# A change to a kernel

A Trainium2 kernel in raw Bass. Each change is traced through the code before it is run; then its result is given, and at the end why.

## The inputs

From the reference program:

~~~python
D_MODEL = 1024
BATCH = 1
SEQ = 256
DEPTH = 1
EPS = 1e-5
NEG_INF = -1e30
A_HEADS = 8
A_HEAD_DIM = 64
A_WIDTH = A_HEADS * A_HEAD_DIM
A_PATTERNS = ((128, 1), (512, 4), (2048, 16))
A_QBLOCK = 64
B_HEADS = 8
B_NOPE = 64
B_ROPE = 32
B_V = 64
B_WIDTH = B_HEADS * B_V
Q_LORA = 256
KV_LORA = 128
ROPE_THETA = 10000.0
B_QBLOCK = 128
OFF_QA = 0
OFF_KA = OFF_QA + A_WIDTH
OFF_VA = OFF_KA + A_WIDTH
OFF_CQ = OFF_VA + A_WIDTH
OFF_CKV = OFF_CQ + Q_LORA
OFF_KR = OFF_CKV + KV_LORA
OFF_GA = OFF_KR + B_ROPE
OFF_GB = OFF_GA + D_MODEL
IN_COLS = OFF_GB + D_MODEL
N_EXPERTS = 32
TOP_K = 4
D_EXPERT = D_MODEL
SWIGLU_LIMIT = 7.0
SWIGLU_ALPHA = 1.702
MOE_BLOCK = 256
kernel_name = "hybrid_dilated_mla_moe_encoder"
_drawn_inputs = setup_inputs
def setup_inputs(seed: int = 0) -> dict:
    key = jax.random.key(seed)
    ks = jax.random.split(key, 20)
    n = jax.random.normal
    f = jnp.float32
    return {
        "x": n(ks[0], (BATCH, SEQ, D_MODEL), f),
        "norm1_g": 1.0 + 0.02 * n(ks[1], (DEPTH, D_MODEL), f),
        "w_in": n(ks[2], (DEPTH, D_MODEL, IN_COLS), f) * D_MODEL ** -0.5,
        "q_a_norm_g": 1.0 + 0.02 * n(ks[3], (DEPTH, Q_LORA), f),
        "kv_a_norm_g": 1.0 + 0.02 * n(ks[4], (DEPTH, KV_LORA), f),
        "w_uq": n(ks[5], (DEPTH, Q_LORA, B_HEADS, B_NOPE + B_ROPE), f) * Q_LORA ** -0.5,
        "w_uk": n(ks[6], (DEPTH, KV_LORA, B_HEADS, B_NOPE), f) * KV_LORA ** -0.5,
        "w_uv": n(ks[7], (DEPTH, KV_LORA, B_HEADS, B_V), f) * KV_LORA ** -0.5,
        "w_a_out": n(ks[8], (DEPTH, A_WIDTH, D_MODEL), f) * A_WIDTH ** -0.5,
        "w_b_out": n(ks[9], (DEPTH, B_WIDTH, D_MODEL), f) * B_WIDTH ** -0.5,
        "w_o": n(ks[10], (DEPTH, D_MODEL, D_MODEL), f) * D_MODEL ** -0.5,
        "norm2_g": 1.0 + 0.02 * n(ks[11], (DEPTH, D_MODEL), f),
        "w_router": n(ks[12], (DEPTH, D_MODEL, N_EXPERTS), f) * D_MODEL ** -0.5,
        "b_router": 0.01 * n(ks[13], (DEPTH, N_EXPERTS), f),
        "w_gate_up": n(ks[14], (DEPTH, N_EXPERTS, D_MODEL, 2 * D_EXPERT), f) * D_MODEL ** -0.5,
        "b_gate_up": 0.02 * n(ks[15], (DEPTH, N_EXPERTS, 2 * D_EXPERT), f),
        "w_down": n(ks[16], (DEPTH, N_EXPERTS, D_EXPERT, D_MODEL), f) * D_EXPERT ** -0.5,
        "b_down": 0.02 * n(ks[17], (DEPTH, N_EXPERTS, D_MODEL), f),
        "final_g": 1.0 + 0.02 * n(ks[18], (D_MODEL,), f),
    }
def setup_inputs(seed=0):
    import zlib
    import numpy as np
    out = dict(_drawn_inputs(seed))
    spreads = {}
    factors = {'q_a_norm_g': 8.0,
     'kv_a_norm_g': 5.21,
     'b_gate_up': 5.153,
     'b_down': 24.136,
     'final_g': 24.584,
     'norm2_g': 3.252,
     'b_router': 4.075}
    for name, (base, spread) in spreads.items():
        noise = np.random.default_rng([zlib.crc32(name.encode()), seed]).standard_normal(out[name].shape)
        drawn = base * np.exp(spread * noise) if base else spread * noise
        out[name] = __import__('jax').numpy.asarray(drawn.astype(out[name].dtype))
    for name, factor in factors.items():
        out[name] = (out[name] * factor).astype(out[name].dtype)
    return out
~~~

## The kernel

This version passes the check below. Parts that the changes do not touch are left out, as marked.

~~~python
import math
from contextlib import ExitStack
import numpy as np
import concourse.bass as bass
from concourse import mybir
F32 = mybir.dt.float32
I32 = mybir.dt.int32
ALU = mybir.AluOpType
ACT = mybir.ActivationFunctionType
AX_X = mybir.AxisListType.X
P = 128
D = 1024
SEQ = 256
TT = SEQ // P
KT = D // P
EPS = 1e-5
HEADS = 8
HD = 64
AW = HEADS * HD
NOPE, ROPE = 64, 32
QK_B = NOPE + ROPE
Q_RANK, KV_RANK = 256, 128
LATENT = Q_RANK + KV_RANK + ROPE
OFF_LATENT = 3 * AW
OFF_GATES = OFF_LATENT + LATENT
SCALE_A = HD ** -0.5
SCALE_B = QK_B ** -0.5
PATTERNS = ((128, 1), (512, 4), (2048, 16))
NEG = -1e30
BIG = 3e38
E = 32
TOP = 4
F = D
LIMIT, ALPHA = 7.0, 1.702
CAP = 64
ROUNDS = SEQ // CAP
BANK = 512
WARM_UP = 2
SLOT = 2048
RING = 16
FRONT = [("latent", 2), ("qk", 4), ("v", 2), ("uq", 1), ("uk", 1), ("uv", 1), ("gates", 8), ("out", 4), ("wo", 4)]
FIRST = {}
for _name, _n in FRONT:
    FIRST[_name] = sum(n for _, n in FRONT[:len(FIRST)])
N_FRONT = sum(n for _, n in FRONT)
UP_SLOTS = KT
DOWN_SLOTS = KT // 2
PER_EXPERT = UP_SLOTS + DOWN_SLOTS
SPARE = 2
UNROLL = RING // math.gcd(RING, PER_EXPERT)
TURNS = UNROLL * PER_EXPERT // RING
def constants():
    p = np.arange(P)
    ident = np.eye(P)
# ... lines 55 to 61 left out
    slots = np.tile(np.concatenate([slot, none, none, slot]), (P, 1))
    before = (p[:, None] < p[None, :]).astype(np.float32)
    ones = np.ones((P, P))
    fold = np.tile(np.eye(E), (P // E, 1))
# ... lines 66 to 76 left out
def build(nc, x, norm1_g, w_in, q_a_norm_g, kv_a_norm_g, w_uq, w_uk, w_uv, w_a_out, w_b_out, w_o,
# ... lines 78 to 80 left out
    fixed_width = place["dist"][0]
    with ExitStack() as ctx:
        def sb(name, shape, dt=F32):
            return ctx.enter_context(nc.sbuf_tensor(name, shape, dt))
        def sem(name):
            return ctx.enter_context(nc.semaphore(name))
        ring = sb("ring", [P, RING, SLOT])
        xrow = sb("xrow", [P, TT, D])
        const = sb("const", [P, fixed_width])
# ... lines 90 to 96 left out
        sums = sb("sums", [P, 16])
# ... lines 98 to 109 left out
        arena = {n: sb(f"area_{n}", [P, w]) for n, w in areas.items()}
        def view(area, at, *shape):
            n = int(np.prod(shape))
            v = arena[area][:, at:at + n]
            if len(shape) == 2:
                v = v.rearrange("p (a b) -> p a b", a=shape[0])
            if len(shape) == 3:
                v = v.rearrange("p (a b c) -> p a b c", a=shape[0], b=shape[1])
            return v
# ... lines 119 to 147 left out
        y_e = view("s", 1024, BANK)
# ... lines 149 to 152 left out
        gatedT = view("o", 1024, 2, 4, P)
# ... lines 154 to 156 left out
        def cst(name):
            a, n = place[name]
            return const[:, a:a + n]
        ident = cst("ident")
        cos2 = cst("cos").rearrange("p (t n) -> p t n", t=TT)
        sin2 = cst("sin").rearrange("p (t n) -> p t n", t=TT)
        slots, before, ones, fold = (cst(n) for n in ("slots", "before", "ones", "fold"))
        spare = ((view("a", 3072, D), view("s", 0, D)), (xrow[:, 0, :], xrow[:, 1, :]))
        ps = ctx.enter_context(nc.psum_tensor("ps", [P, 8, BANK], F32))
        GATE, UP, Y, MIX = 4, 5, 6, 7
        s_g1, s_g2c = sem("g1_loaded"), sem("g2_col_loaded")
        s_x, s_const, s_tab, s_small, s_mid = (sem("x_loaded0"), sem("x_loaded1")), sem("const_loaded"), sem("table_loaded"), sem("small_loaded"), sem("mid_loaded")
        s_xagain = sem("x_again")
        s_bias, s_gf = sem("bias_loaded"), sem("final_g_loaded")
        spared, opened = (sem("spare_loaded0"), sem("spare_loaded1")), sem("sums_opened")
        loaded = [sem(f"slot_loaded{s}") for s in range(RING)]
        freed = sem("ring_freed")
        squares, power, ms = sem("squares"), sem("power"), sem("mean_squares")
        xs_ready, hT_ps, hT_v, hT_a = sem("xs_ready"), sem("hT_ps"), sem("hT_vector"), sem("hT_scalar")
        zeroed, cleared = sem("zeroed"), sem("cleared")
        lat_sq, cn_ready, kr_ready = sem("latent_squares"), sem("cn_ready"), sem("kr_ready")
# ... lines 178 to 181 left out
        roped, pool_step = sem("roped"), sem("pool_step")
# ... lines 183 to 199 left out
        act_ready, actT_done, actT_ready, y_ready = (sem(n) for n in ("act_ready", "actT_done", "actT_ready", "y_ready"))
        first_rows = sem("first_rows")
        clamped2, raised, scattered = sem("clamped_up"), sem("raised"), sem("scattered")
# ... lines 203 to 215 left out
        def slot(n, *shape):
            v = ring[:, n % RING, 0:int(np.prod(shape))]
            if len(shape) == 2:
                v = v.rearrange("p (a b) -> p a b", a=shape[0])
            return v
        def place_of(n, first):
            r = n if first and n < N_FRONT + RING else n - SPARE
            return r % RING, r // RING + 1
        def through(name):
            return FIRST[name] + dict(FRONT)[name]
        block = ctx.enter_context(nc.Block())
        @block.sync
        def _(sp):
# ... lines 229 to 251 left out
            for n, (dst, src) in enumerate(front):
                if n >= RING:
                    sp.wait_ge(freed, n - RING + 1)
                sp.dma_start(dst, src).then_inc(loaded[n % RING], 16)
            def expert_load(i, n, out_to=None):
                u, j = divmod(n - N_FRONT, PER_EXPERT)
                if j < UP_SLOTS:
                    src = up_rows[:, bass.ds(i * (UNROLL * KT) + (u * KT + j), 1), :]
                else:
                    src = down_rows[:, bass.ds(i * (UNROLL * KT) + (u * KT + 2 * (j - UP_SLOTS)), 2), :]
                if out_to is None:
                    at = place_of(n, isinstance(i, int))[0]
                    dst = ring[:, at:at + 1, :] if j < UP_SLOTS else slot(at, 2, D)
                    sp.dma_start(dst, src).then_inc(loaded[at], 16)
                else:
                    for part, dst in enumerate(out_to):
                        sp.dma_start(dst, src[:, 0, part * D:(part + 1) * D]).then_inc(spared[n % 2], 16)
            for n in range(N_FRONT, N_FRONT + UNROLL * PER_EXPERT):
                if n < N_FRONT + RING:
                    sp.wait_ge(freed, n - RING + 1)
                    expert_load(0, n)
                elif n < N_FRONT + RING + SPARE:
                    if n == N_FRONT + RING + 1:
                        sp.wait_ge(opened, 1)
                    expert_load(0, n, spare[n - N_FRONT - RING])
                else:
                    sp.wait_ge(freed, n - RING + 1 - (SPARE if n < N_FRONT + RING + SPARE + RING - SPARE else 0))
                    expert_load(0, n)
            sp.wait_ge(freed, N_FRONT + RING + SPARE)
            sp.dma_start(gf[:, :], final_g.rearrange("(a d) -> a d", a=1).to_broadcast([P, D])).then_inc(s_gf, 16)
            with sp.Fori(1, E // UNROLL) as i:
                for n in range(N_FRONT, N_FRONT + UNROLL * PER_EXPERT):
                    sp.wait_ge(freed, i * (UNROLL * PER_EXPERT) + (n - RING + 1))
                    expert_load(i, n)
            sp.wait_ge(freed, N_FRONT + E * PER_EXPERT)
            sp.wait_ge(over_ready, 1)
            any_over = sp.value_load(over[0:1, ROUNDS * E:ROUNDS * E + 1])
            with sp.If(any_over > 0):
                done = sp.alloc_register("over_done_sp")
                sp.reg_mov(done, 0)
                with sp.Fori(1, ROUNDS) as r:
                    with sp.Fori(0, E) as e:
                        need = sp.value_load(over[0:1, bass.ds(r * E + e, 1)])
                        with sp.If(need > 0):
                            k = sp.snap(done)
                            row = sp.snap(e * KT)
                            sp.reg_add(done, done, 1)
                            sp.wait_ge(scattered, k + 1)
                            for j in range(UP_SLOTS):
                                sp.dma_start(ring[:, j:j + 1, :], up_rows[:, bass.ds(row + j, 1), :]).then_inc(v_loaded, 16)
# ... lines 302 to 307 left out
        def _(pool):
            pool.memset(eps[:, :], -0.5).then_inc(zeroed, 1)
            pool.wait_ge(zeroed, 1)
            for t in range(TT):
                pool.wait_ge(ms, t + 1)
                pool.tensor_tensor(sums[:, 2 + t:3 + t], sums[:, 2 + t:3 + t], eps[:, 0:1], ALU.pow).then_inc(power, 1)
            pool.wait_ge(hT_ps, 4)
            pool.memset(qmT, 0.0).then_inc(cleared, 1)
            pool.wait_ge(ms, 3)
            pool.tensor_tensor(sums[:, 8:12], sums[:, 8:12], eps[:, 0:4], ALU.pow).then_inc(power, 1)
            steps = 0
            def turn(rows, a, b, heads):
                nonlocal steps
                half = ROPE // 2
                if heads:
                    c, s = (t.unsqueeze(2).to_broadcast([P, TT, HEADS, ROPE]) for t in (cos2, sin2))
                else:
                    c, s = cos2, sin2
                pool.tensor_tensor(a, rows, c, ALU.mult).then_inc(pool_step, 1)
                pool.tensor_tensor(b, rows, s, ALU.mult).then_inc(pool_step, 1)
                steps += 2
                pool.wait_ge(pool_step, steps)
                if heads:
                    pool.tensor_tensor(rows[:, :, :, 0:half], a[:, :, :, 0:half], b[:, :, :, half:ROPE], ALU.add)
                    return pool.tensor_tensor(rows[:, :, :, half:ROPE], a[:, :, :, half:ROPE], b[:, :, :, 0:half], ALU.add)
                pool.tensor_tensor(rows[:, :, 0:half], a[:, :, 0:half], b[:, :, half:ROPE], ALU.add)
                return pool.tensor_tensor(rows[:, :, half:ROPE], a[:, :, half:ROPE], b[:, :, 0:half], ALU.add)
            pool.wait_ge(kr_ready, 1)
            turn(kr, kr_c[:, :, :], kr_b[:, :, :], False).then_inc(pool_step, 1)
            steps += 1
            pool.wait_ge(pool_step, steps)
            pool.tensor_copy(kcat[:, :, :, NOPE:QK_B], kr.unsqueeze(2).to_broadcast([P, TT, HEADS, ROPE])).then_inc(roped, 1)
            pool.wait_ge(s_tab, 16)
            for k in range(HEADS):
                if k >= 2:
                    pool.wait_ge(max_ready, k - 1)
                pool.tensor_scalar(bias_a[:, k % 2, :], dist, -2.0 ** (-8.0 * (k + 1) / HEADS), None, ALU.mult).then_inc(pool_step, 1)
                steps += 1
                pool.wait_ge(pool_step, steps)
                pool.tensor_tensor(bias_a[:, k % 2, :], bias_a[:, k % 2, :], log_count, ALU.add).then_inc(biased, 1)
            pool.wait_ge(qb_ready, 2)
            turn(qb.rearrange("p t (h e) -> p t h e", h=HEADS)[:, :, :, NOPE:QK_B], rope_a, rope_b, True).then_inc(roped, 1)
            pool.wait_ge(s_done, 2 * HEADS)
            pool.memset(up_bias, 0.0).then_inc(cleared, 1)
            pool.wait_ge(pv_done, HEADS)
            pool.memset(y_e, 0.0).then_inc(cleared, 1)
            pool.memset(routing[:, :, :], 0.0).then_inc(moe_zero, 1)
            pool.memset(logits[:, :, E:E + TOP], BIG).then_inc(moe_zero, 1)
            pool.memset(strike[:, :, TOP:8], BIG).then_inc(moe_zero, 1)
            for n in range(2 * TT):
                t = n % TT
                pool.wait_ge(ms, 4 + n)
                pool.tensor_tensor(sums[:, 2 + t:3 + t], sums[:, 2 + t:3 + t], eps[:, 0:1], ALU.pow).then_inc(power, 1)
                if n == TT - 1:
                    pool.memset(gated[:, 1], 0.0).then_inc(moe_zero, 1)
        @block.scalar
        def _(act):
            nc.scalar.dma_start(const[:, :], table[:, 0:fixed_width]).then_inc(s_const, 16)
            for t in range(TT):
                act.wait_ge(s_x[t], 16)
                act.activation(arena["h"][:, t * D:(t + 1) * D], xrow[:, t, :], ACT.Square, accum_out=sums[:, t:t + 1]).then_inc(squares, 1)
            act.wait_ge(s_g1, 16)
            act.wait_ge(squares, TT)
            for j in (2, 3):
                act.wait_ge(hT_ps, j + 1)
                for k in range(2):
                    last = act.activation(hT[:, 2 * j + k, :], ps[:, j, k * SEQ:(k + 1) * SEQ], ACT.Copy,
                                          scale=g1[:, 2 * j + k:2 * j + k + 1])
                last.then_inc(hT_a, 1)
            with nc.allow_non_contiguous_dma(reason="norm weights as columns, 1.4k words"):
                act.dma_start(gq[:, :], q_a_norm_g[0].rearrange("(k p) -> p k", p=P)).then_inc(s_small, 16)
                act.dma_start(gkv[:, :], kv_a_norm_g[0].rearrange("(k p) -> p k", p=P)).then_inc(s_small, 16)
                act.dma_start(g2_col[:, :], norm2_g[0].rearrange("(k p) -> p k", p=P)).then_inc(s_g2c, 16)
            act.dma_start(arena["t"][:, :], table[:, fixed_width:table_width]).then_inc(s_tab, 16)
            act.dma_start(router_w[:, :, :], w_router[0].rearrange("(k p) e -> p k e", p=P)).then_inc(s_mid, 16)
            act.dma_start(router_b[:, :], b_router[0:1, :].to_broadcast([P, E])).then_inc(s_mid, 16)
            for t in range(TT):
                act.wait_ge(freed, through("latent"))
                act.activation(cn[:, t, 0:Q_RANK], ps[:, 4 + t, 0:Q_RANK], ACT.Square, accum_out=sums[:, 4 + t:5 + t])
                act.activation(cn[:, t, Q_RANK:], ps[:, 4 + t, Q_RANK:Q_RANK + KV_RANK], ACT.Square,
                               accum_out=sums[:, 6 + t:7 + t]).then_inc(lat_sq, 1)
            act.wait_ge(freed, through("qk"))
            act.wait_ge(hT_ps, 4)
            for j in range(2):
                last = act.activation(kT[:, 2 * j:2 * j + 2, :], ps[:, 2 + j, :].rearrange("p (a b) -> p a b", a=2), ACT.Copy)
            last.then_inc(k_ready, 1)
            def exps(k):
                act.wait_ge(max_ready, k + 1)
                for t in range(TT):
                    src, scale = (probs[:, k % 2, t, :], 1.0) if k < HEADS else (ps[:, k % 2, t * SEQ:(t + 1) * SEQ], SCALE_B)
                    last = act.activation(probs[:, k % 2, t, :], src, ACT.Exp, bias=soft[:, k % 2, t:t + 1], scale=scale,
                                          accum_out=soft[:, k % 2, 2 + t:3 + t])
                last.then_inc(exp_done, 1)
            def take_probsT(k):
                act.wait_ge(pT_ps, k + 1)
                act.activation(probsT[:, k % 2], ps[:, 2 + k % 2, :].rearrange("p (a b) -> p a b", a=TT), ACT.Copy).then_inc(pT_ready, 1)
            exps(0)
            exps(1)
            act.wait_ge(freed, through("v"))
            for t in range(TT):
                last = act.activation(va[:, t, :], ps[:, 6 + t, :], ACT.Copy)
# ... lines 409 to 463 left out
            def take_mix(dst):
                return act.activation(dst, ps[:, MIX, :], ACT.Copy)
# ... lines 466 to 486 left out
            with act.If(any_over > 0):
                done = act.alloc_register("over_done_act")
                act.reg_mov(done, 0)
                with act.Fori(1, ROUNDS) as r:
                    with act.Fori(0, E) as e:
                        need = act.value_load(over[0:1, bass.ds(r * E + e, 1)])
                        with act.If(need > 0):
# ... lines 494 to 500 left out
                            act.wait_ge(v_cl, k + 1)
                            act.activation(sig, gate_c, ACT.Sigmoid, scale=ALPHA).then_inc(v_sig, 1)
                            act.wait_ge(v_yd, k + 1)
                            act.activation(y_e, ps[:, Y, :], ACT.Copy).then_inc(v_y, 1)
                            act.wait_ge(scattered, k + 2)
                            act.reg_add(done, done, 1)
                        act.nop()
                act.nop()
            for t in range(TT):
                act.wait_ge((first_rows, scattered)[t], 1)
                for n in range(2):
                    act.activation(h2[:, t, n * BANK:(n + 1) * BANK], ps[:, 2 * t + n, :], ACT.Square, scale=D ** -0.5,
                                   accum_out=sums[:, 4 + 2 * t + n:5 + 2 * t + n]).then_inc(fin_sq, 1)
            for m in range(2 * TT):
                t, a = m // 2, m % 2 * BANK
                act.wait_ge(fin_ready, m + 1)
                act.dma_start(out_rows[:, t:t + 1, a:a + BANK], xrow[:, t:t + 1, a:a + BANK]).then_inc(s_out, 16)
            act.wait_ge(s_out, 16 * 2 * TT)
        @block.vector
        def _(dve):
            step = [0]
            def step_wait():
                dve.wait_ge(dve_step, step[0])
            def stepped(ins):
                ins.then_inc(dve_step, 1)
                step[0] += 1
            for t in range(TT):
                dve.wait_ge(squares, t + 1)
                dve.tensor_scalar(sums[:, 2 + t:3 + t], sums[:, t:t + 1], 1.0 / D, EPS, ALU.mult, ALU.add).then_inc(ms, 1)
                dve.wait_ge(power, t + 1)
                dve.tensor_scalar(xs[:, t, :], xrow[:, t, :], sums[:, 2 + t:3 + t], None, ALU.mult).then_inc(xs_ready, 1)
            dve.wait_ge(s_g1, 16)
            for j in (0, 1):
                dve.wait_ge(hT_ps, j + 1)
                dve.tensor_tensor(hT[:, 2 * j:2 * j + 2, :], ps[:, j, :].rearrange("p (a b) -> p a b", a=2),
                                  g1[:, 2 * j:2 * j + 2].unsqueeze(2).to_broadcast([P, 2, SEQ]), ALU.mult).then_inc(hT_v, 1)
            dve.wait_ge(lat_sq, TT)
            stepped(dve.tensor_scalar(sums[:, 8:10], sums[:, 4:6], 1.0 / Q_RANK, EPS, ALU.mult, ALU.add))
            dve.tensor_scalar(sums[:, 10:12], sums[:, 6:8], 1.0 / KV_RANK, EPS, ALU.mult, ALU.add).then_inc(ms, 1)
            for t in range(TT):
                last = dve.tensor_copy(kr[:, t, :], ps[:, 4 + t, Q_RANK + KV_RANK:LATENT])
# ... lines 542 to 546 left out
            last.then_inc(cn_ready, 1)
            dve.wait_ge(freed, through("qk"))
            dve.wait_ge(cleared, 1)
            for j in range(2):
# ... lines 551 to 553 left out
            last.then_inc(q_ready, 1)
            dve.wait_ge(s_small, 32)
            dve.wait_ge(cT_ps, 1)
            dve.tensor_tensor(cT[:, 0:2, :], ps[:, 4, :].rearrange("p (a b) -> p a b", a=2),
# ... lines 558 to 572 left out
            def norms(k):
                b = k % 2
                dve.wait_ge(exp_done, k + 1)
                stepped(dve.reciprocal(soft[:, b, 4:6], soft[:, b, 2:4]))
                step_wait()
                for t in range(TT):
                    last = dve.tensor_scalar(probs[:, b, t, :], probs[:, b, t, :], soft[:, b, 4 + t:5 + t], None, ALU.mult)
                last.then_inc(probs_ready, 1)
            def take_o(p):
                dve.wait_ge(pv_done, p + 1)
                dve.tensor_copy(oT[:, p, :], ps[:, 4 + p % 2, 0:SEQ]).then_inc(o_ready, 1)
            def take_gates(g):
                dve.wait_ge(freed, FIRST["gates"] + g + 1)
                dve.tensor_copy(gateT[:, 2 * g:2 * g + 2, :], ps[:, 6 + g % 2, :].rearrange("p (a b) -> p a b", a=2)).then_inc(gz_ready, 1)
# ... lines 587 to 601 left out
            take_gates(0)
            dve.wait_ge(s_mid, 32)
            dve.wait_ge(s_g2c, 16)
            dve.tensor_tensor(router_w[:, :, :], router_w[:, :, :], g2_col[:, :].unsqueeze(2).to_broadcast([P, KT, E]), ALU.mult).then_inc(router_ready, 1)
            for k in range(HEADS, 2 * HEADS):
                if k + 2 < 2 * HEADS:
# ... lines 608 to 614 left out
            for d in range(KT):
                dve.wait_ge(ab_done, d + 1)
                dve.wait_ge(gates_on, d % 4 + 1)
                stepped(dve.tensor_tensor(gateT[:, d:d + KT + 1:KT, :], gateT[:, d:d + KT + 1:KT, :],
                                          ps[:, d % 4, :].rearrange("p (a b) -> p a b", a=2), ALU.mult))
                step_wait()
                dve.tensor_tensor(gateT[:, d, :], gateT[:, d, :], gateT[:, KT + d, :], ALU.add).then_inc(merged, 1)
            dve.wait_ge(s_xagain, 16)
            dve.wait_ge(s_bias, 32)
            dve.wait_ge(moe_zero, 3)
            counts = ps[:, GATE, P:P + (TT + 1) * E]
            def residual(t, n):
                dve.wait_ge(*((wo_done, 1), (wo_done, 1), (wo_done, 2), (freed, through("wo")))[2 * t + n])
                dve.tensor_tensor(xrow[:, t, n * BANK:(n + 1) * BANK], xrow[:, t, n * BANK:(n + 1) * BANK], ps[:, 4 + 2 * t + n, :],
                                  ALU.add).then_inc(x2_ready, 1)
            def take_x2T(t):
                dve.wait_ge(x2T_ps, 2 * t + 1)
                dve.tensor_copy(x2T[:, 0:4, t * P:(t + 1) * P], ps[:, 2 * t, :].rearrange("p (a b) -> p a b", a=4)).then_inc(x2T_v, 1)
            def mean_square(t):
                return dve.scalar_tensor_tensor(out=sums[:, 2 + t:3 + t], in0=sums[:, 4 + 2 * t:5 + 2 * t], scalar=EPS,
                                                in1=sums[:, 5 + 2 * t:6 + 2 * t], op0=ALU.add, op1=ALU.add)
            def choose(t):
# ... lines 637 to 640 left out
                stepped(dve.scalar_tensor_tensor(out=logits[:, t, 0:E], in0=ps[:, 5, t * E:(t + 1) * E], scalar=sums[:, 2 + t:3 + t],
                                                 in1=router_b[:, :], op0=ALU.mult, op1=ALU.add))
                step_wait()
                stepped(dve.max(best[:, t, :], logits[:, t, 0:E]))
                step_wait()
                stepped(dve.tensor_copy(strike[:, t, 0:TOP], best[:, t, 0:TOP]))
                dve.tensor_scalar(sums[:, 12 + t:13 + t], best[:, t, 0:1], -1.0, None, ALU.mult).then_inc(top_ready, 1)
                step_wait()
                stepped(dve.match_replace(struck[:, t, :], strike[:, t, :], logits[:, t, :], -BIG))
                step_wait()
                dve.tensor_scalar(chosen[:, t, :], struck[:, t, 0:E], -BIG, None, ALU.is_equal).then_inc(chosen_ready, 1)
            def normed(t, n):
                a = n * BANK
                dve.scalar_tensor_tensor(out=h2[:, t, a:a + BANK], in0=xrow[:, t, a:a + BANK], scalar=sums[:, 2 + t:3 + t], in1=g2[:, a:a + BANK],
                                         op0=ALU.mult, op1=ALU.mult).then_inc(h2_ready, 1)
# ... lines 656 to 675 left out
            def build_places(r):
                return dve.tensor_scalar(places[:, :, r * E:(r + 1) * E], struck[:, :, 0:E], -float(1 + CAP * r), None, ALU.add)
            def build_picks(b, je):
                for t in range(TT):
                    last = dve.tensor_scalar(pick[:, b, t, :], slots[:, 0:CAP], places[:, t, bass.ds(je, 1)], None, ALU.is_equal)
                return last
            def build_gated(b, e, je):
                for t in range(TT):
                    dve.tensor_scalar(gated[:, b, t, :], slots, places[:, t, bass.ds(je, 1)], routing[:, t, bass.ds(e, 1)],
                                      ALU.is_equal, ALU.mult)
                return dve.tensor_copy(expert_row[:, b, :], ident[:, bass.ds(e, 1)].to_broadcast([P, CAP]))
            def clamp_gate():
                return dve.tensor_scalar(gate_c, ps[:, GATE, :], LIMIT, None, ALU.min)
            def clamp_up():
                return dve.tensor_scalar(up_c, ps[:, UP, :], LIMIT, -LIMIT, ALU.min, ALU.max)
# ... lines 691 to 740 left out
            with dve.If(any_over > 0):
# ... lines 742 to 744 left out
                with dve.Fori(1, ROUNDS) as r:
                    with dve.Fori(0, E) as e:
                        need = dve.value_load(over[0:1, bass.ds(r * E + e, 1)])
                        with dve.If(need > 0):
# ... lines 749 to 759 left out
                            dve.wait_ge(v_sig, k + 1)
                            dve.tensor_tensor(act_v, up_c, sig, ALU.mult).then_inc(v_act, 1)
                            dve.wait_ge(v_aTd, k + 1)
                            dve.tensor_copy(actT, ps[:, MIX, :]).then_inc(v_aT, 1)
                            dve.wait_ge(scattered, k + 2)
                            dve.reg_add(done, done, 1)
                        dve.nop()
                dve.nop()
            def last_norm(t, n):
                dve.wait_ge(power, 6 + t)
                dve.scalar_tensor_tensor(out=xrow[:, t, n * BANK:(n + 1) * BANK], in0=ps[:, 2 * t + n, :], scalar=sums[:, 2 + t:3 + t],
                                         in1=gf[:, n * BANK:(n + 1) * BANK], op0=ALU.mult, op1=ALU.mult).then_inc(fin_ready, 1)
            dve.wait_ge(s_gf, 16)
            dve.wait_ge(fin_sq, 2)
            mean_square(0).then_inc(ms, 1)
            last_norm(0, 0)
            last_norm(0, 1)
            dve.wait_ge(fin_sq, 4)
            mean_square(1).then_inc(ms, 1)
            last_norm(1, 0)
            last_norm(1, 1)
        @block.tensor
        def _(pe):
            def arrived(n):
                pe.wait_ge(loaded[n % RING], 16 * (n // RING + 1))
            pe.wait_ge(s_const, 16)
            for n in range(WARM_UP):
                pe.matmul(ps[:, 7, 0:SEQ], ident, const[:, 0:SEQ], start=True, stop=True)
            for t in range(TT):
                pe.wait_ge(xs_ready, t + 1)
                for k in range(KT):
                    last = pe.transpose(ps[:, k // 2, k % 2 * SEQ + t * P:k % 2 * SEQ + (t + 1) * P], xs[:, t, k * P:(k + 1) * P], ident)
                    if t == TT - 1 and k % 2:
                        last.then_inc(hT_ps, 1)
            for k in range(KT):
# ... lines 795 to 801 left out
                if k == 3:
                    last.then_inc(freed, 1)
            last.then_inc(freed, 1)
            for k in range(KT):
                if k % 2 == 0:
# ... lines 807 to 819 left out
            def scores(k):
                for t in range(TT):
                    if k < HEADS:
                        q, key = qmT[:, k, t * P:(t + 1) * P], kT[:, k // 2, :]
                    else:
                        q, key = qTb[0:QK_B, k - HEADS, t * P:(t + 1) * P], kTb[0:QK_B, k - HEADS, :]
                    last = pe.matmul(ps[:, k % 2, t * SEQ:(t + 1) * SEQ], q, key, start=True, stop=True)
                last.then_inc(s_done, 1)
            def turn_probs(k):
                pe.wait_ge(probs_ready, k + 1)
                if k >= 2:
                    pe.wait_ge(pT_ready, k - 1)
                for c in range(TT):
                    for t in range(TT):
                        last = pe.transpose(ps[:, 2 + k % 2, c * SEQ + t * P:c * SEQ + (t + 1) * P], probs[:, k % 2, t, c * P:(c + 1) * P], ident)
                last.then_inc(pT_ps, 1)
            def attend(p):
                pe.wait_ge(pT_ready, 2 * p + 2)
                if p >= 2:
                    pe.wait_ge(o_ready, p - 1)
                v = va if p < HEADS // 2 else vb
                for c in range(TT):
                    for o in range(2):
                        h = (2 * p + o) % HEADS
                        last = pe.matmul(ps[o * HD:(o + 1) * HD, 4 + p % 2, 0:SEQ], v[:, c, h * HD:(h + 1) * HD], probsT[:, o, c, :],
                                         start=c == 0, stop=c == TT - 1)
                last.then_inc(pv_done, 1)
# ... lines 847 to 896 left out
            def gates(g):
                n = FIRST["gates"] + g
                arrived(n)
                if g >= 2:
                    pe.wait_ge(gz_ready, g - 1)
                w = slot(n, KT, 2 * P)
                for c in range(2):
                    for k in range(KT):
                        last = pe.matmul(ps[:, 6 + g % 2, c * SEQ:(c + 1) * SEQ], w[:, k, c * P:(c + 1) * P], hT[:, k, :], start=k == 0, stop=k == KT - 1)
                last.then_inc(freed, 1)
# ... lines 907 to 913 left out
            def mix_out(d, m):
                w = slot(FIRST["out"] + d // 4 * 2 + m, 4, BANK)
                for c in range(4):
                    last = pe.matmul(ps[:, d % 4, m * SEQ:(m + 1) * SEQ], w[:, c, d % 4 * P:(d % 4 + 1) * P], oT[:, 4 * m + c, :],
                                     start=c == 0, stop=c == 3)
                return last
# ... lines 920 to 945 left out
            def turn_rows(t, j):
                pe.wait_ge(x2_ready, 2 * t + j + 1)
                for k in range(4):
                    a = (4 * j + k) * P
                    last = pe.transpose(ps[:, 2 * t + j, k * P:(k + 1) * P], xrow[:, t, a:a + P], ident)
                last.then_inc(x2T_ps, 1)
            def route(t, j):
                pe.wait_ge((x2T_v, x2T_a)[j], t + 1)
                for q in range(4):
                    k = 4 * j + q
                    last = pe.matmul(ps[q * E:(q + 1) * E, 4, 0:P], router_w[:, k, :], x2T[:, k, t * P:(t + 1) * P], start=j == 0, stop=j == 1)
                if j == 1:
                    last.then_inc(part_done, 1)
            def add_parts(t):
                pe.wait_ge(part_ready, t + 1)
                pe.matmul(ps[:, 5, t * E:(t + 1) * E], part_rows[:, t, :], fold, start=True, stop=True).then_inc(logit_done, 1)
            def open_sums(t, n):
                return pe.matmul(ps[:, 2 * t + n, :], ident, xrow[:, t, n * BANK:(n + 1) * BANK], start=True, stop=False, skip_group_check=True)
            def project(t, k, n):
                w = slot(FIRST["wo"] + k // 2, 2, D)
                return pe.matmul(ps[:, 4 + 2 * t + n, :], gateT[:, k, t * P:(t + 1) * P], w[:, k % 2, n * BANK:(n + 1) * BANK],
                                 start=k == 0, stop=k == KT - 1)
            for k in range(KT):
# ... lines 969 to 971 left out
                for n in range(2):
                    last = project(0, k, n)
                if k == 0:
                    last.then_inc(freed, 1)
            last.then_inc(wo_done, 1)
            pe.wait_ge(router_ready, 1)
            for k in range(KT):
                last = project(1, k, 0)
                if k == 3:
                    turn_rows(0, 0)
                    turn_rows(0, 1)
                if k == 5:
                    route(0, 0)
# ... lines 985 to 987 left out
            for k in range(KT):
                last = project(1, k, 1)
                if k % 2:
                    last.then_inc(freed, 1)
                if k == 3:
                    turn_rows(1, 0)
# ... lines 994 to 1008 left out
            def gather(b, first=False):
                for t in range(TT):
                    if first:
                        pe.wait_ge(h2_ready, 2 * t + 2)
                    for n in range(2):
                        last = pe.matmul(ps[n * CAP:(n + 1) * CAP, MIX, :], pick[:, b, t, :], h2[:, t, n * BANK:(n + 1) * BANK],
                                         start=t == 0, stop=t == TT - 1)
                return last
            def turn(rows):
                for c in range(4):
                    last = pe.transpose(ps[:, MIX, c * P:(c + 1) * P], rows[:, c * P:(c + 1) * P], ident)
                return last
            def turn_gated(b, bank=MIX):
                for n in range(2):
                    for t in range(TT):
                        last = pe.transpose(ps[:, bank, (2 * n + t) * P:(2 * n + t + 1) * P], gated[:, b, t, n * P:(n + 1) * P], ident)
                return last
            def lhs(rows, k):
                a = k % 4 * P + k // 4 * CAP
                return rows[:, a:a + CAP]
            def halves(at):
                return ring[:, at, 0:F], ring[:, at, F:2 * F]
            def up_tile(b, k, w, up_sem):
                for bank in (UP, GATE):
                    for n in range(2):
                        last = pe.matmul(ps[n * CAP:(n + 1) * CAP, bank, :], lhs(xT_e[:, b], k), w[bank - GATE][:, n * BANK:(n + 1) * BANK],
                                         start=k == 0, stop=k == KT - 1, skip_group_check=True)
                    if bank == UP and k == KT - 1:
                        last.then_inc(up_sem, 1)
                return last
            def up_biases(b):
                for bank in (GATE, UP):
                    for n in range(2):
                        a = (bank - GATE) * F + n * BANK
                        pe.matmul(ps[n * CAP:(n + 1) * CAP, bank, :], expert_row[:, b, :], up_bias[:, a:a + BANK],
                                         start=False, stop=False, skip_group_check=True)
            def down_tile(k, w):
                for n in range(2):
                    last = pe.matmul(ps[n * CAP:(n + 1) * CAP, Y, :], lhs(actT, k), w[:, n * BANK:(n + 1) * BANK],
                                     start=k == 0, stop=k == KT - 1, skip_group_check=True)
                return last
            def scatter(b, tiles=range(TT)):
                for t in tiles:
                    for n in range(2):
                        last = pe.matmul(ps[:, 2 * t + n, :], gatedT[:, b, 2 * n + t, :], y_e, start=False, stop=False, skip_group_check=True)
                return last
            pe.wait_ge(pick_ready, 1)
            gather(0, first=True).then_inc(gathered, 1)
            open_sums(1, 1).then_inc(opened, 1)
            pe.wait_ge(xe_ready, 1)
            turn(x_e).then_inc(xT_done, 1)
            pe.wait_ge(first_gates, 1)
# ... lines 1061 to 1064 left out
            def experts(i):
                for u in range(UNROLL):
                    e = i * UNROLL + u
                    b = u % 2
                    def use(j):
                        n = N_FRONT + u * PER_EXPERT + j
                        if isinstance(i, int) and 0 <= n - N_FRONT - RING < SPARE:
                            pe.wait_ge(spared[n % 2], 32)
                            return spare[n - N_FRONT - RING]
                        at, count = place_of(n, isinstance(i, int))
                        pe.wait_ge(loaded[at], i * (16 * TURNS) + 16 * count)
                        return halves(at)
                    for k in range(KT):
                        up_tile(b, k, use(k), up_done).then_inc(freed, 1)
                        if k == 0:
                            pe.wait_ge(pick_ready, e + 2)
                            gather(1 - b).then_inc(gathered, 1)
                        if k == 4:
                            pe.wait_ge(y_ready, e + 1)
                            scatter(1 - b, (0,))
                        if k == 2:
                            pe.wait_ge(xe_ready, e + 2)
                            turn(x_e).then_inc(xT_done, 1)
                        if k == 5:
                            pe.wait_ge(xT_ready, e + 2)
                            pe.wait_ge(gated_ready, e + 1)
                            turn_gated(b).then_inc(gT_done, 1)
                        if k == 6:
                            up_biases(b)
                    scatter(1 - b, (1,))
                    pe.wait_ge(gT_ready, e + 1)
                    pe.wait_ge(act_ready, e + 1)
                    turn(act_v).then_inc(actT_done, 1)
                    pe.wait_ge(actT_ready, e + 1)
                    for j in range(DOWN_SLOTS):
                        w = use(UP_SLOTS + j)
                        down_tile(2 * j, w[0])
                        last = down_tile(2 * j + 1, w[1])
                        last.then_inc(freed, 1)
            experts(0)
            with pe.Fori(1, E // UNROLL) as i:
                experts(i)
            pe.wait_ge(y_ready, E + 1)
            for t in range(TT):
                scatter((E - 1) % 2, (t,)).then_inc((first_rows, scattered)[t], 1)
            pe.wait_ge(over_ready, 1)
            any_over = pe.value_load(over[0:1, ROUNDS * E:ROUNDS * E + 1])
            with pe.If(any_over > 0):
                done = pe.alloc_register("over_done_pe")
                pe.reg_mov(done, 0)
                with pe.Fori(1, ROUNDS) as r:
                    with pe.Fori(0, E) as e:
                        need = pe.value_load(over[0:1, bass.ds(r * E + e, 1)])
                        with pe.If(need > 0):
# ... lines 1119 to 1133 left out
                            turn(act_v).then_inc(v_aTd, 1)
                            pe.wait_ge(v_aT, k + 1)
                            for j in range(KT):
                                last = down_tile(j, slot(UP_SLOTS + j // 2, 2, D)[:, j % 2, :])
                            last.then_inc(v_yd, 1)
                            pe.wait_ge(v_y, k + 1)
                            scatter(0).then_inc(scattered, 1)
                            pe.reg_add(done, done, 1)
                        pe.nop()
                pe.nop()
            pe.nop()
INPUTS = ["x", "norm1_g", "w_in", "q_a_norm_g", "kv_a_norm_g", "w_uq", "w_uk", "w_uv", "w_a_out", "w_b_out", "w_o",
          "norm2_g", "w_router", "b_router", "w_gate_up", "b_gate_up", "w_down", "b_down", "final_g"]
def kernel(**inputs):
# ... lines 1148 to 1151 left out
    for name in INPUTS:
        a = np.ascontiguousarray(inputs[name])
        arrays[f"in_{name}"] = a
        args.append(nc.dram_tensor(f"in_{name}", a.shape, mybir.dt.from_np(a.dtype), kind="ExternalInput").ap())
    table = constants()[0]
    arrays["in_table"] = table
    args.append(nc.dram_tensor("in_table", table.shape, F32, kind="ExternalInput").ap())
    out = nc.dram_tensor("out", (1, SEQ, D), F32, kind="ExternalOutput").ap()
# ... lines 1160 to 1162 left out
~~~

## The check

Each version is built for the chip and then run in the instruction-level simulator with its race detector on. The run must end, and the outputs must be finite and agree with the reference within bounds. A version can fail by a data race, a semaphore race, a deadlock, NaN or inf, wrong values, a read of memory that it has not written, or a refusal by the build. The simulator fills memory that was never written with NaN and refuses most reads of bytes that still belong to an earlier tile. The race detector takes semaphore waits and drains, with what follows from them, as order. Queue order serves between TensorE's matmuls and transposes, except in the row-tile case below; on another engine it does not order a compute instruction's write after an earlier compute instruction's read, whatever the distance. It also counts as data races, when nothing orders them, two engines on one PSUM bank and 32-partition quadrant, reads included; two matmuls from different row tiles of one tiling mode into one bank and quadrant; and two Pool instructions in which different Q7 cores both read or both write the same 16 partitions, the cores being counted from each operand's start partition. A wait on an engine's compute instruction covers its earlier compute instructions. Most reads of SBUF or PSUM bytes last written under another tensor's name are refused, padding included.

## Change 1, to the kernel above

~~~diff
--- before.py
+++ after.py
@@ -35,7 +35,7 @@
 CAP = 64
 ROUNDS = SEQ // CAP
 BANK = 512
-WARM_UP = 2
+WARM_UP = 4
 SLOT = 2048
 RING = 16
 FRONT = [("latent", 2), ("qk", 4), ("v", 2), ("uq", 1), ("uk", 1), ("uv", 1), ("gates", 8), ("out", 4), ("wo", 4)]
@@ -165,7 +165,7 @@
         ps = ctx.enter_context(nc.psum_tensor("ps", [P, 8, BANK], F32))
         GATE, UP, Y, MIX = 4, 5, 6, 7
         s_g1, s_g2c = sem("g1_loaded"), sem("g2_col_loaded")
-        s_x, s_const, s_tab, s_small, s_mid = (sem("x_loaded0"), sem("x_loaded1")), sem("const_loaded"), sem("table_loaded"), sem("small_loaded"), sem("mid_loaded")
+        s_x, s_ident, s_const, s_tab, s_small, s_mid = (sem("x_loaded0"), sem("x_loaded1")), sem("ident_loaded"), sem("const_loaded"), sem("table_loaded"), sem("small_loaded"), sem("mid_loaded")
         s_xagain = sem("x_again")
         s_bias, s_gf = sem("bias_loaded"), sem("final_g_loaded")
         spared, opened = (sem("spare_loaded0"), sem("spare_loaded1")), sem("sums_opened")
@@ -275,7 +275,7 @@
                         sp.wait_ge(opened, 1)
                     expert_load(0, n, spare[n - N_FRONT - RING])
                 else:
-                    sp.wait_ge(freed, n - RING + 1 - (SPARE if n < N_FRONT + RING + SPARE + RING - SPARE else 0))
+                    sp.wait_ge(freed, n - RING + 1 - (SPARE if n < N_FRONT + RING + SPARE + RING else 0))
                     expert_load(0, n)
             sp.wait_ge(freed, N_FRONT + RING + SPARE)
             sp.dma_start(gf[:, :], final_g.rearrange("(a d) -> a d", a=1).to_broadcast([P, D])).then_inc(s_gf, 16)
@@ -332,6 +332,7 @@
                     return pool.tensor_tensor(rows[:, :, :, half:ROPE], a[:, :, :, half:ROPE], b[:, :, :, 0:half], ALU.add)
                 pool.tensor_tensor(rows[:, :, 0:half], a[:, :, 0:half], b[:, :, half:ROPE], ALU.add)
                 return pool.tensor_tensor(rows[:, :, half:ROPE], a[:, :, half:ROPE], b[:, :, 0:half], ALU.add)
+            pool.wait_ge(s_const, 16)
             pool.wait_ge(kr_ready, 1)
             turn(kr, kr_c[:, :, :], kr_b[:, :, :], False).then_inc(pool_step, 1)
             steps += 1
@@ -362,10 +363,11 @@
                     pool.memset(gated[:, 1], 0.0).then_inc(moe_zero, 1)
         @block.scalar
         def _(act):
-            nc.scalar.dma_start(const[:, :], table[:, 0:fixed_width]).then_inc(s_const, 16)
+            act.dma_start(ident, table[:, 0:P]).then_inc(s_ident, 16)
             for t in range(TT):
                 act.wait_ge(s_x[t], 16)
-                act.activation(arena["h"][:, t * D:(t + 1) * D], xrow[:, t, :], ACT.Square, accum_out=sums[:, t:t + 1]).then_inc(squares, 1)
+                act.activation(arena["h"][:, t * D:t * D + BANK], xrow[:, t, 0:BANK], ACT.Square, scale=D ** -0.5,
+                               accum_out=sums[:, 12 + 2 * t:13 + 2 * t]).then_inc(squares, 1)
             act.wait_ge(s_g1, 16)
             act.wait_ge(squares, TT)
             for j in (2, 3):
@@ -378,6 +380,7 @@
                 act.dma_start(gq[:, :], q_a_norm_g[0].rearrange("(k p) -> p k", p=P)).then_inc(s_small, 16)
                 act.dma_start(gkv[:, :], kv_a_norm_g[0].rearrange("(k p) -> p k", p=P)).then_inc(s_small, 16)
                 act.dma_start(g2_col[:, :], norm2_g[0].rearrange("(k p) -> p k", p=P)).then_inc(s_g2c, 16)
+            act.dma_start(const[:, P:fixed_width], table[:, P:fixed_width]).then_inc(s_const, 16)
             act.dma_start(arena["t"][:, :], table[:, fixed_width:table_width]).then_inc(s_tab, 16)
             act.dma_start(router_w[:, :, :], w_router[0].rearrange("(k p) e -> p k e", p=P)).then_inc(s_mid, 16)
             act.dma_start(router_b[:, :], b_router[0:1, :].to_broadcast([P, E])).then_inc(s_mid, 16)
@@ -525,8 +528,13 @@
                 ins.then_inc(dve_step, 1)
                 step[0] += 1
             for t in range(TT):
+                dve.wait_ge(s_x[t], 16)
+                stepped(dve.tensor_tensor_reduce(arena["h"][:, t * D + BANK:(t + 1) * D], xrow[:, t, BANK:D], xrow[:, t, BANK:D], 1.0 / D, 0.0,
+                                                 ALU.mult, ALU.add, sums[:, 13 + 2 * t:14 + 2 * t]))
+                step_wait()
                 dve.wait_ge(squares, t + 1)
-                dve.tensor_scalar(sums[:, 2 + t:3 + t], sums[:, t:t + 1], 1.0 / D, EPS, ALU.mult, ALU.add).then_inc(ms, 1)
+                dve.scalar_tensor_tensor(out=sums[:, 2 + t:3 + t], in0=sums[:, 12 + 2 * t:13 + 2 * t], scalar=EPS,
+                                         in1=sums[:, 13 + 2 * t:14 + 2 * t], op0=ALU.add, op1=ALU.add).then_inc(ms, 1)
                 dve.wait_ge(power, t + 1)
                 dve.tensor_scalar(xs[:, t, :], xrow[:, t, :], sums[:, 2 + t:3 + t], None, ALU.mult).then_inc(xs_ready, 1)
             dve.wait_ge(s_g1, 16)
@@ -619,6 +627,7 @@
                                           ps[:, d % 4, :].rearrange("p (a b) -> p a b", a=2), ALU.mult))
                 step_wait()
                 dve.tensor_tensor(gateT[:, d, :], gateT[:, d, :], gateT[:, KT + d, :], ALU.add).then_inc(merged, 1)
+            dve.wait_ge(s_const, 16)
             dve.wait_ge(s_xagain, 16)
             dve.wait_ge(s_bias, 32)
             dve.wait_ge(moe_zero, 3)
@@ -782,9 +791,9 @@
         def _(pe):
             def arrived(n):
                 pe.wait_ge(loaded[n % RING], 16 * (n // RING + 1))
-            pe.wait_ge(s_const, 16)
+            pe.wait_ge(s_ident, 16)
             for n in range(WARM_UP):
-                pe.matmul(ps[:, 7, 0:SEQ], ident, const[:, 0:SEQ], start=True, stop=True)
+                pe.matmul(ps[:, 7, 0:P], ident, ident, start=True, stop=True)
             for t in range(TT):
                 pe.wait_ge(xs_ready, t + 1)
                 for k in range(KT):
@@ -975,6 +984,7 @@
                     last.then_inc(freed, 1)
             last.then_inc(wo_done, 1)
             pe.wait_ge(router_ready, 1)
+            pe.wait_ge(s_const, 16)
             for k in range(KT):
                 last = project(1, k, 0)
                 if k == 3:
@@ -1047,11 +1057,9 @@
                     last = pe.matmul(ps[n * CAP:(n + 1) * CAP, Y, :], lhs(actT, k), w[:, n * BANK:(n + 1) * BANK],
                                      start=k == 0, stop=k == KT - 1, skip_group_check=True)
                 return last
-            def scatter(b, tiles=range(TT)):
-                for t in tiles:
-                    for n in range(2):
-                        last = pe.matmul(ps[:, 2 * t + n, :], gatedT[:, b, 2 * n + t, :], y_e, start=False, stop=False, skip_group_check=True)
-                return last
+            def scatter(b, n):
+                t, half = divmod(n, 2)
+                return pe.matmul(ps[:, n, :], gatedT[:, b, 2 * half + t, :], y_e, start=False, stop=False, skip_group_check=True)
             pe.wait_ge(pick_ready, 1)
             gather(0, first=True).then_inc(gathered, 1)
             open_sums(1, 1).then_inc(opened, 1)
@@ -1079,9 +1087,6 @@
                         if k == 0:
                             pe.wait_ge(pick_ready, e + 2)
                             gather(1 - b).then_inc(gathered, 1)
-                        if k == 4:
-                            pe.wait_ge(y_ready, e + 1)
-                            scatter(1 - b, (0,))
                         if k == 2:
                             pe.wait_ge(xe_ready, e + 2)
                             turn(x_e).then_inc(xT_done, 1)
@@ -1091,10 +1096,13 @@
                             turn_gated(b).then_inc(gT_done, 1)
                         if k == 6:
                             up_biases(b)
-                    scatter(1 - b, (1,))
+                    pe.wait_ge(y_ready, e + 1)
+                    for n in range(3):
+                        scatter(1 - b, n)
                     pe.wait_ge(gT_ready, e + 1)
                     pe.wait_ge(act_ready, e + 1)
                     turn(act_v).then_inc(actT_done, 1)
+                    scatter(1 - b, 3)
                     pe.wait_ge(actT_ready, e + 1)
                     for j in range(DOWN_SLOTS):
                         w = use(UP_SLOTS + j)
@@ -1105,8 +1113,10 @@
             with pe.Fori(1, E // UNROLL) as i:
                 experts(i)
             pe.wait_ge(y_ready, E + 1)
-            for t in range(TT):
-                scatter((E - 1) % 2, (t,)).then_inc((first_rows, scattered)[t], 1)
+            for n in range(2 * TT):
+                last = scatter((E - 1) % 2, n)
+                if n % 2:
+                    last.then_inc((first_rows, scattered)[n // 2], 1)
             pe.wait_ge(over_ready, 1)
             any_over = pe.value_load(over[0:1, ROUNDS * E:ROUNDS * E + 1])
             with pe.If(any_over > 0):
@@ -1137,7 +1147,9 @@
                                 last = down_tile(j, slot(UP_SLOTS + j // 2, 2, D)[:, j % 2, :])
                             last.then_inc(v_yd, 1)
                             pe.wait_ge(v_y, k + 1)
-                            scatter(0).then_inc(scattered, 1)
+                            for n in range(2 * TT):
+                                last = scatter(0, n)
+                            last.then_inc(scattered, 1)
                             pe.reg_add(done, done, 1)
                         pe.nop()
                 pe.nop()
~~~

### Trace

1. The hunks, in order.
   - `WARM_UP` 2 to 4.
   - New semaphore `s_ident`.
   - SP's slack of `SPARE` now holds up to `n < N_FRONT + RING + SPARE + RING`.
   - Pool waits `s_const` before the first `turn`.
   - ACT loads `ident` alone, squares only columns 0:512 of each row, and puts sums in columns 12 and 14.
   - ACT loads `const[:, P:fixed_width]` later.
   - DVE squares columns 512:1024 into sums 13 and 15 and adds the halves.
   - DVE waits `s_const` before the residual.
   - PE waits `s_ident`; its warm-up reads `ident` only and writes bank 7, columns 0:128.
   - PE waits `s_const` after `router_ready`.
   - `scatter(b, n)` handles one bank. The k == 4 scatter and its wait go, three scatters follow the up tiles and one follows `turn(act_v)`.
   - The tail and overflow scatters are rewritten.

2. Warm-up: four matmuls write bank 7 with `start=True`, on one engine and one full tile, so queue order serves. The narrower output leaves columns 128:256 unwritten. The later printed uses of bank 7 open with `start=True`, or are transposes, before they are read. Closed.

3. Ring counts. N_FRONT = 2+4+2+1+1+1+8+4+4 = 27, PER_EXPERT = 12, UNROLL = 4, TURNS = 3. Loads 43 and 44 go to the spares; from 45 on, `place_of` uses r = n - 2. Does the wider slack let SP overwrite a slot too soon?
   - n = 45: r = 43, slot 11, last holding tile 27, which needs `freed` 28. The wait is 45-15-2 = 28.
   - n = 59, altered: r = 57, slot 9, holder r = 41, which is tile 41. That needs 42; the wait falls from 44 to 42.
   - n = 60: slot 10, holder tile 42, needs 43; the wait is 43.
   - n = 61: r = 59, slot 11, holder r = 43, which is tile 45. That needs 46; the wait is 46, without the slack.
   - First trip of `Fori`, n = 27, i = 1: 48+12 = 60. Global load 75 has r = 73, slot 9, holder r = 57, tile 59, needs 60.

   The new boundary is exact. Semaphore `loaded[9]`: PE's wait for 48 on tile 41 precedes the matmul that gives `freed` 42, so the fourth increment cannot serve the third wait. Tiles 41 and 42 are expert 1's third and fourth up tiles; each `up_tile` increments `freed` on its last matmul. Closed.

4. Split constants. Is `ident` at columns 0:P of the table? `constants` is partly left out, so `place` cannot be read; nothing printed contradicts it.
   The two DMAs write disjoint columns and raise different semaphores, so neither count can be met by the other. Readers:
   - PE's transposes follow `s_ident`.
   - DVE's `expert_row` reads `ident` long after `hT_ps`, which PE raises after its wait.
   - Pool's `cos2` and `sin2` follow its own new wait.
   - DVE's `slots` follows the wait before `s_xagain`.
   - PE's `fold` in `add_parts` follows `router_ready` and `s_const`.

   No printed read of the late columns precedes its engine's wait.

5. Can the late load deadlock? ACT issues it after `hT_ps` 4. That needs `xs_ready`, which needs `power` 1 and 2 from Pool. Pool raises those before its `s_const` wait. Pool also already waits `ms` 3, which follows `lat_sq` from ACT after this DMA is issued. No cycle.

6. The split square. ACT's scale 1024**-0.5 = 1/32 makes the sum of x²/1024 over 512 columns; DVE multiplies x·x by 1/1024 and adds. `scalar_tensor_tensor` gives (a + EPS) + b: the mean plus EPS once. Same value up to rounding.
   - Columns: t = 0 uses 12 and 13, t = 1 uses 14 and 15; `sums` has 16.
   - DVE's own accumulator is read after `stepped` and `step_wait`; the Trainium skill's VectorE page says that a DVE read after write needs such a semaphore. ACT's half is read after `squares` t+1.
   - DVE waits `s_x[t]` 16 itself before it reads `xrow`.
   - The two inputs of `tensor_tensor_reduce` start at partition 0, both in SBUF.

   Its positional argument order is the builder's affair; scale, scalar, two operators and accumulator are a consistent set.

7. Scratch in area "h". ACT writes 0:512 and 1024:1536, DVE 512:1024 and 1536:2048, so they are disjoint. Could `hT`, if it lies there, collide? ACT's `hT` writes follow `hT_ps`, which follows `xs_ready`, which follows DVE's waited scratch writes. DVE's `hT` writes follow `squares` 2 and its own `step_wait`. Ordered either way.

8. Reuse of sums 12 and 13: `choose` writes 12+t much later on DVE, and queue order does not cover a write after a read. The reading instruction raises `ms`, Pool waits it and raises `power`, and DVE waits `power` t+1. The chain closes it. `dve_step` gains two steps through `step[0]`, so later counts move along with it.

9. Scatter indices. n = 0..3 gives (t, half) = (0,0), (0,1), (1,0), (1,1), bank n = 2t+half and gatedT index 2·half+t: 0, 2, 1, 3. The old nest gave the same pairs. In `experts`, n = 0, 1, 2 then 3: each bank once.

10. What did the removed wait at k == 4 protect?
   - `y_e` and bank Y: `y_ready` e+1 is still awaited before the scatters and before `down_tile` writes Y.
   - MIX at k == 5: `xT_ready` e+2 covers the previous reader. MIX at `turn(act_v)`: `gT_ready` e+1 does.
   - UP and GATE: expert e-1's `act_ready` was awaited before its `turn(act_v)`.

   Scatters signal nobody inside the loop, so moving them later starves no engine; producing y of e-1 needs down tiles already issued.

11. Does scatter 3, now after `actT_done`, race with an overwrite? It reads `y_e` and `gatedT[1-b]`. Expert e's `y_e` must follow its down tiles, issued after scatter 3; a wait on them covers earlier PE instructions. `gatedT[1-b]` is next rewritten after expert e+1's `gT_done`. For e = 0, b = 0: scatter(1, ·) after `y_ready` 1; e = 31 leaves gatedT[1] for the tail.

12. Tail: n = 1 raises `first_rows`, n = 3 raises `scattered`, as before; ACT reads banks 0 and 1 while PE may write 2 and 3, which are other banks. The overflow branch raises `scattered` once, on its fourth scatter.

13. Weighing: no printed line yields a fault. The riskiest new access is SP's overwrite of slots 9 and 10 by loads 59 and 60; waits of 42 and 43 meet the last readers exactly. Left over are the column of `ident` and the builder's form of `tensor_tensor_reduce`. The forecast is a pass.

Verdict before the run: it passes the check (chance of passing: 88 in 100).

### Result

The version passed the check.

## Why change 1 passed

A near version failed with a data race:

~~~text
RaceCondition: Single-core race (core 0)
READ(const) without proper synchronization with prior op WRITE(const) that updates const_loaded to 16, but this READ only waited on const_loaded >= 0. The prior op is SDMA packets on HWDGE queue of Activation (qActDynamicHW) engines 0,1,2,3,4,5,6,7,8,9,10,11,12,13,14,15 (#1 on engine 0).
Prior Instruction I-847 : ACT DMACopy out=[dt.float32@const_set+128:[[800, 128], [1, 672]]] in=[dt.float32@in_table_set+128:[[1568, 128], [1, 672]]] queue=qActDynamicHW mode=Copy oob_is_err=True cce_op=AluOpType.bypass single_packet=False ant_dge_precooked=True  update:S[const_loaded]+=16
[cut]
~~~

From that version to this one:

~~~diff
--- before.py
+++ after.py
@@ -333,4 +333,5 @@
                 pool.tensor_tensor(rows[:, :, 0:half], a[:, :, 0:half], b[:, :, half:ROPE], ALU.add)
                 return pool.tensor_tensor(rows[:, :, half:ROPE], a[:, :, half:ROPE], b[:, :, 0:half], ALU.add)
+            pool.wait_ge(s_const, 16)
             pool.wait_ge(kr_ready, 1)
             turn(kr, kr_c[:, :, :], kr_b[:, :, :], False).then_inc(pool_step, 1)
@@ -364,5 +365,4 @@
         def _(act):
             act.dma_start(ident, table[:, 0:P]).then_inc(s_ident, 16)
-            act.dma_start(const[:, P:fixed_width], table[:, P:fixed_width]).then_inc(s_const, 16)
             for t in range(TT):
                 act.wait_ge(s_x[t], 16)
@@ -381,4 +381,5 @@
                 act.dma_start(gkv[:, :], kv_a_norm_g[0].rearrange("(k p) -> p k", p=P)).then_inc(s_small, 16)
                 act.dma_start(g2_col[:, :], norm2_g[0].rearrange("(k p) -> p k", p=P)).then_inc(s_g2c, 16)
+            act.dma_start(const[:, P:fixed_width], table[:, P:fixed_width]).then_inc(s_const, 16)
             act.dma_start(arena["t"][:, :], table[:, fixed_width:table_width]).then_inc(s_tab, 16)
             act.dma_start(router_w[:, :, :], w_router[0].rearrange("(k p) e -> p k e", p=P)).then_inc(s_mid, 16)
@@ -627,4 +628,5 @@
                 step_wait()
                 dve.tensor_tensor(gateT[:, d, :], gateT[:, d, :], gateT[:, KT + d, :], ALU.add).then_inc(merged, 1)
+            dve.wait_ge(s_const, 16)
             dve.wait_ge(s_xagain, 16)
             dve.wait_ge(s_bias, 32)
@@ -983,4 +985,5 @@
             last.then_inc(wo_done, 1)
             pe.wait_ge(router_ready, 1)
+            pe.wait_ge(s_const, 16)
             for k in range(KT):
                 last = project(1, k, 0)
~~~

The easiest place to break was the split of the `const` load. At first `pe.wait_ge(s_const, 16)` stood at the head of PE, and Pool and DVE inherited it: `kr_ready` follows DVE's `lat_sq` wait, which follows PE's latent matmuls. The change turns that wait into `s_ident`, which covers only the `ident` columns, so the readers of the rest need their order from elsewhere.

Three lines supply it. Pool's `pool.wait_ge(s_const, 16)` stands before the first `turn`, which reads `cos2` and `sin2`. DVE's stands before its residual and the routing work that reads `slots`. PE's stands after `router_ready`, before `fold`.

The near version already loads `const[:, P:fixed_width]` separately, and the differing lines add all three waits. Its message says a READ(const) "only waited on const_loaded >= 0", with the prior write at `const_set+128`, 672 columns wide. The reader is cut from the message; it is likely Pool's `turn`, the earliest printed reader. The load is also moved, but later, which orders no reader.

The deciding rule is in the message and the DMA skill page: a DMA's data is there only after its full semaphore count. ACT issues the load before the work that produces `lat_sq`, so Pool's wait closes no cycle.

On a chip. No chip run of this version is shown, and a pass in the simulator leaves that open.

The trace in hindsight. Step 4 decided it: it lists the readers of the split constants and finds a wait before each printed one, the fault that the near version shows. Step 13 ranked the ring slots as riskier, yet its numbers recount: loads 59 and 60 wait 42 and 43, after tiles 41 and 42. Step 4 rested on the left-out `place` for the column of `ident`; step 7 found `hT` ordered wherever it lies. The run settles, in the simulator, that `ident` is covered by the first load and that the operand order of `tensor_tensor_reduce` is accepted.

To carry over. When one load is split in two and the first wait is moved to the new semaphore, list every engine that reads the second part and find its own wait or a chain from an engine that has one, since engines that inherited order through the old wait lose it.
